# A change to a kernel

A Trainium2 kernel in Tile for eight cores. Each change is traced through the code before it is run; then its result is given, and at the end why.

## The inputs

From the reference program:

~~~python
D_MODEL = 2048
BATCH = 1
SEQ = 256
DEPTH = 1
HEAD_DIM = 128
MIX_WIDTH = D_MODEL
NSA_HEADS = MIX_WIDTH // 2 // HEAD_DIM
NSA_KV_GROUPS = 2
NSA_HPG = NSA_HEADS // NSA_KV_GROUPS
MOBA_HEADS = MIX_WIDTH // 2 // HEAD_DIM
CMP_LEN = 32
CMP_STRIDE = 16
CMP_HIDDEN = HEAD_DIM
SEL_LEN = 64
SEL_TOPK = 16
WINDOW = 512
MOBA_BLOCK = 256
MOBA_TOPK = 3
D_FF = 4 * D_MODEL
ROPE_THETA = 10000.0
EPS = 1e-6
NSA_Q_CHUNK = 64
MOBA_Q_CHUNK = 16
NSA_Q_W = NSA_HEADS * HEAD_DIM
NSA_KV_W = NSA_KV_GROUPS * HEAD_DIM
NSA_GATE_W = 3 * NSA_HEADS
MOBA_W = MOBA_HEADS * HEAD_DIM
IN_WIDTHS = (NSA_Q_W,) + (NSA_KV_W,) * 6 + (NSA_GATE_W, MOBA_W, MOBA_W, MOBA_W)
IN_COLS = sum(IN_WIDTHS)
kernel_name = 'hymba_nsa_moba_sandwich_adaln_block'
_drawn_inputs = setup_float32
def setup_float32(seed: int = 0) -> dict:
    key = jax.random.key(0)
    ks = jax.random.split(key, 18)
    nrm = lambda k, shape, s: jax.random.normal(k, shape, jnp.float32) * s
    L = DEPTH
    return {
        'x': nrm(ks[0], (BATCH, SEQ, D_MODEL), 1.0),
        'c': nrm(ks[1], (BATCH, D_MODEL), 1.0),
        'w_ada': nrm(ks[2], (L, D_MODEL, 6 * D_MODEL), 0.5 * D_MODEL ** -0.5),
        'b_ada': nrm(ks[3], (L, 6 * D_MODEL), 0.01),
        'pre_norm_mix': 1.0 + nrm(ks[4], (L, D_MODEL), 0.05),
        'post_norm_mix': 1.0 + nrm(ks[5], (L, D_MODEL), 0.05),
        'w_in': nrm(ks[6], (L, D_MODEL, IN_COLS), D_MODEL ** -0.5),
        'cmp_k_pos': nrm(ks[7], (L, CMP_LEN, HEAD_DIM), 0.1),
        'cmp_k_w1': nrm(ks[8], (L, CMP_LEN * HEAD_DIM, CMP_HIDDEN), (CMP_LEN * HEAD_DIM) ** -0.5),
        'cmp_k_w2': nrm(ks[9], (L, CMP_HIDDEN, HEAD_DIM), CMP_HIDDEN ** -0.5),
        'cmp_v_pos': nrm(ks[10], (L, CMP_LEN, HEAD_DIM), 0.1),
        'cmp_v_w1': nrm(ks[11], (L, CMP_LEN * HEAD_DIM, CMP_HIDDEN), (CMP_LEN * HEAD_DIM) ** -0.5),
        'cmp_v_w2': nrm(ks[12], (L, CMP_HIDDEN, HEAD_DIM), CMP_HIDDEN ** -0.5),
        'w_o': nrm(ks[13], (L, MIX_WIDTH, D_MODEL), MIX_WIDTH ** -0.5),
        'pre_norm_ffn': 1.0 + nrm(ks[14], (L, D_MODEL), 0.05),
        'post_norm_ffn': 1.0 + nrm(ks[15], (L, D_MODEL), 0.05),
        'w_up': nrm(ks[16], (L, D_MODEL, D_FF), D_MODEL ** -0.5),
        'w_down': nrm(ks[17], (L, D_FF, D_MODEL), D_FF ** -0.5),
    }
def setup_float32(seed=0):
    import zlib
    import numpy as np
    out = dict(_drawn_inputs(seed))
    spreads = {}
    factors = {'b_ada': 3.394,
     'pre_norm_mix': 4.004,
     'post_norm_mix': 3.463,
     'cmp_k_pos': 8.0,
     'cmp_v_pos': 9.184,
     'pre_norm_ffn': 3.57,
     'post_norm_ffn': 3.918}
    for name, (base, spread) in spreads.items():
        noise = np.random.default_rng([zlib.crc32(name.encode()), seed]).standard_normal(out[name].shape)
        drawn = base * np.exp(spread * noise) if base else spread * noise
        out[name] = __import__('jax').numpy.asarray(drawn.astype(out[name].dtype))
    for name, factor in factors.items():
        out[name] = (out[name] * factor).astype(out[name].dtype)
    return out
def setup_inputs():
    return {k: jnp.asarray(v).astype(jnp.bfloat16) for k, v in setup_float32(0).items()}
~~~

## The kernel

This version passes the check below. Parts that the changes do not touch are left out, as marked.

~~~python
import math
import ml_dtypes
import numpy as np
import concourse.bass as bass
from concourse import mybir
from concourse.libnrt import (
    TRN2_NUM_CORES_PER_NODE as NODE,
    PhysicalAddress,
    get_dma_mask_from_physical,
    logical_to_physical_core_id,
)
from concourse.kernels.custom_comms.operand import DstId, remote_transfer
BF = mybir.dt.bfloat16
F32 = mybir.dt.float32
AF = mybir.ActivationFunctionType
ALU = mybir.AluOpType
AX = mybir.AxisListType
ENG = mybir.EngineType
D = 2048
T = 256
DH = 128
EPS = 1e-6
NEG = -1e30
INV_RT_D = 1.0 / math.sqrt(D)
KV0, QM0, VM0 = 1024, 2584, 4632
def input_shard_spec():
    ax = ("core_a", "core_b", "hbm")
    return {"w_up": (None, None, ax), "w_down": (None, ax, None)}
# ... lines 29 to 39 left out
        pa = PhysicalAddress.from_phys(dst)
        out.append((d, DstId(rid=pa.rid, pnc=pa.pnc), mask))
    return out
def _tables():
# ... lines 44 to 62 left out
    cb = np.concatenate([ident, mask, cm.reshape(128, 32), tok], 1).astype(ml_dtypes.bfloat16)
    bones = (p[:, None] // 8 == p[None, :] // 8).astype(np.float32)
    return rope, role, cb, bones
def kernel(tc, ins, outs):
# ... lines 67 to 70 left out
    G = [list(range(8))]
# ... lines 72 to 75 left out
    def load(dst, src, small=False):
        h = nc.sync.dma_start(out=dst, in_=src)
        if small:
            return h
        if len(chain) >= window[0]:
            tc.add_manual_dep(h.ins, chain[-window[0]].ins.name, dep, reason="load window")
        while held:
            tc.add_manual_dep(h.ins, held.pop().ins.name, dep, reason="an exchange goes first")
        chain.append(h)
        return h
    with (
        tc.sbuf_pool(name="w", bufs=1) as wp,
        tc.sbuf_pool(name="a", bufs=1) as ap,
        tc.sbuf_pool(name="tmp", bufs=2) as tp,
        tc.sbuf_pool(name="w8", bufs=12) as w8,
        tc.psum_pool(name="pm", bufs=3) as pm,
        tc.psum_pool(name="pss", bufs=3) as ps_s,
        tc.psum_pool(name="pst", bufs=2) as ps_t,
    ):
        modall = ap.tile([128, 8, 4], F32, name="modall")
        modall2 = ap.tile([128, 8, 2], F32, name="modall2")
        modall4 = ap.tile([128, 8, 4], F32, name="modall4")
        modall3 = ap.tile([128, 8, 2], F32, name="modall3")
        kvr = ap.tile([128, 7, 272], BF, name="kvr")
        qkr = ap.tile([128, 4, 256], BF, name="qkr")
        call = ap.tile([128, 8, 32], F32, name="call")
        orx = [[ap.tile([128, 1024], BF, name=f"orx{h}{q}") for q in range(2)] for h in range(2)]
        hrx = [ap.tile([128, 8, 16, 16], BF, name=f"hrx{h}") for h in range(2)]
        drx = [[ap.tile([128, n], BF, name=f"drx{h}{q}") for q, n in enumerate(w_)]
               for h, w_ in enumerate([[1024, 1024], [1024, 512, 256, 256]])]
        frx = [ap.tile([128, 8, 256], BF, name=f"frx{h}") for h in range(2)]
        shared = [modall, modall2, modall3, modall4, kvr, qkr, call, *orx[0], *orx[1], *hrx, *drx[0], *drx[1], *frx]
# ... lines 108 to 114 left out
        def vload(dst, n, key):
            nc.sync.dma_start(out=dst[16 * n:16 * n + 16, :], in_=ins[key][0].rearrange("(k f) -> k f", k=16))
        vec1 = wp.tile([32, 128], BF, name="vec1")
        vec2 = wp.tile([48, 128], BF, name="vec2")
        x = w8.tile([128, 2, D], BF, name="w8")
# ... lines 120 to 122 left out
        cb = wp.tile([128, 304], BF, name="cb")
# ... lines 124 to 128 left out
        sel = wp.tile([128, 8, 128], BF, name="sel")
# ... lines 130 to 132 left out
        brow = wp.tile([6, 256], BF, name="brow")
        nc.sync.dma_start(out=brow[:], in_=ins["b_ada"][0].rearrange("(j c) -> j c", j=6)[:, bass.ds(pid * 256, 256)])
        wada = {}
        def load_ada(j, cuts=(0, 8, 16)):
            if cuts[0] == 0:
                wada[j] = w8.tile([128, 16, 256], BF, name="w8")
            v = ins["w_ada"][0, :, bass.ds(pid * 256 + 2048 * j, 256)].rearrange("(k p) c -> p k c", p=128)
            for a_, b_ in zip(cuts, cuts[1:]):
                load(wada[j][:, a_:b_], v[:, a_:b_])
# ... lines 142 to 145 left out
        def load_in(s, q):
            if q == 0:
                wc[s] = w8.tile([128, 16, 256], BF, name="w8")
            v = ins["w_in"][0, :, bass.ds(offs[s], 256)].rearrange("(k p) c -> p k c", p=128)
            load(wc[s][:, 8 * q:8 * q + 8], v[:, 8 * q:8 * q + 8])
        hT = w8.tile([128, 16, T], BF, name="w8")
# ... lines 152 to 155 left out
        def load_up(n, ks=(0, 8)):
            m, q = divmod(n, 2)
            if q == 0 and ks[0] == 0:
                wu.append(w8.tile([128, 16, 256], BF, name="w8"))
            ks = slice(8 * q + ks[0], 8 * q + ks[1])
            load(wu[m][:, ks], wuv[:, ks, 256 * m:256 * m + 256])
        def load_down():
            n = len(wd)
            w = w8.tile([128, 8, 512], BF, name="w8")
            wd.append(w)
            for q in range(2):
                load(w[:, 4 * q:4 * q + 4], wdv[:, 4 * q:4 * q + 4, 512 * n:512 * n + 512])
# ... lines 168 to 170 left out
        ):
            sems = iter(cc.sems)
            eps = ap.tile([128, 1], F32, name="eps")
            one = ap.tile([1, 1], BF, name="one")
            ones = ap.tile([128, 128], F32, name="ones")
            csrc = ap.tile([128, 2, 16], F32, name="csrc")
            with tc.manual_schedule(engines={ENG.DVE}):
                nc.vector.memset(eps[:], EPS)
                vpid = nc.vector.partition_id()
                vq = vpid & 3
# ... lines 181 to 184 left out
            def inv_sqrt(dst, src, plus=None):
                lg = tp.tile([128, 1], F32, name="lg")
                nc.scalar.activation(lg[:], src, AF.Ln, bias=eps[:] if plus is None else plus)
                nc.scalar.activation(dst, lg[:], AF.Exp, scale=-0.5)
            def gather(dst, src):
                sem = next(sems)
                inc = cc.remote_dma_broadcast_einops(dst, src, remote_sem=sem, repeat="R p f -> S p R f")
                cc.wait_inc(sem, inc, acquire=[dst])
            def alltoall(dst, src):
                sem = next(sems)
                inc = cc.remote_dma_broadcast_einops(dst, src, remote_sem=sem, rearrange="R (S t) f -> S (R t) f",
                                                     sizes={"t": 16})
                cc.wait_inc(sem, inc, acquire=[dst])
            ss = ap.tile([128, 3], F32, name="ss")
            rstd = ap.tile([128, 2], F32, name="rstd")
            half0, half1 = slice(0, D // 2), slice(D // 2, D)
            junk = [tp.tile([128, D], BF, name="osrc") for _ in range(2)]
            px = [(ps_s if g < 3 else pm).tile([128, 4, T], BF, name="sc" if g < 3 else "mm") for g in range(4)]
            def turn(q):
                for k in range(16):
                    nc.tensor.transpose(px[k // 4][:, k % 4, 128 * q:128 * q + 128], x[:, q, 128 * k:128 * k + 128], ident)
            with tc.manual_schedule(engines={ENG.DVE, ENG.Activation}):
                nc.scalar.activation(junk[0][:], x[:, 0], AF.Square, scale=INV_RT_D, accum_out=ss[:, 0:1])
                pv = ps_t.tile([128, 32], BF, name="pt")
                nc.tensor.transpose(pv[:], vec1[:], ident[0:32, 0:32])
                scratch = pm.tile([128, 256], F32, name="mm")
                for _ in range(15):
                    nc.tensor.matmul(scratch[:], lhsT=ident, rhs=cb[:, 0:256], start=True, stop=True)
                vt = ap.tile([128, 32], F32, name="vt")
                nc.vector.tensor_copy(vt[:], pv[:])
                pre_m = vt[:, 16:32]
                nc.vector.tensor_tensor_reduce(junk[1][:, half1], x[:, 1, half1], x[:, 1, half1], 1.0 / D, EPS,
                                               ALU.mult, ALU.add, ss[:, 2:3])
                inv_sqrt(rstd[:, 0:1], ss[:, 0:1])
                ec = ap.tile([128, 16], F32, name="ec")
                nc.scalar.activation(ec[:], vt[:, 0:16], AF.Exp, scale=-1.0)
                nc.scalar.activation(junk[1][:, half0], x[:, 1, half0], AF.Square, scale=INV_RT_D, accum_out=ss[:, 1:2])
                nc.vector.tensor_scalar(x[:, 0], x[:, 0], rstd[:, 0:1], None, op0=ALU.mult)
                turn(0)
                nc.vector.tensor_scalar(ec[:], ec[:], 1.0, None, op0=ALU.add)
                nc.vector.reciprocal(ec[:], ec[:])
                sil = ap.tile([128, 16], BF, name="sil")
                nc.vector.tensor_mul(sil[:], ec[:], vt[:, 0:16])
                inv_sqrt(rstd[:, 1:2], ss[:, 1:2], ss[:, 2:3])
                nc.vector.tensor_scalar(x[:, 1], x[:, 1], rstd[:, 1:2], None, op0=ALU.mult)
            def warm(src, widths):
                scratch = pm.tile([128, 512], F32, name="mm")
                for w_ in widths:
                    nc.tensor.matmul(scratch[:, 0:w_], lhsT=ident, rhs=src[:].rearrange("p a b -> p (a b)")[:, 0:w_],
                                     start=True, stop=True)
            def ada(j, wide=44, ks=range(16)):
                pa = ps_t.tile([128, 2, wide], F32, name="pt")
                for i in range(2):
                    for k in ks:
                        blocks(pa[:, i], j, i, [k], ks[0], ks[-1])
                return pa[:, :, 0]
            def blocks(dst, j, i, ks, first=0, last=15):
                for k in ks:
                    last_ = nc.tensor.matmul(dst, lhsT=wada[j][:, k, 128 * i:128 * i + 128],
                                     rhs=sil[:, k:k + 1].broadcast_to([128, dst.shape[1]]),
                                     start=(k == first), stop=(k == last))
                return last_
            ms1 = ap.tile([128, 4], F32, name="ms1")
            def table(s, eng):
                rt = wp.tile([128, 2, 256], F32, name=f"rtab{s}")
                eng.tensor_scalar(rt[:, 0], rope[:, 0:256], role[:, 2 * s:2 * s + 1], role[:, 2 * s + 1:2 * s + 2],
                                  op0=ALU.mult, op1=ALU.add)
                eng.tensor_scalar(rt[:, 1], rope[:, 256:512], role[:, 2 * s:2 * s + 1], None, op0=ALU.mult)
                return rt
            with tc.manual_schedule(engines={ENG.DVE, ENG.Activation}):
                pa0 = ps_t.tile([128, 3, 32], F32, name="pt")
                pa1 = ps_t.tile([128, 32], F32, name="pt")
                pbr = pm.tile([128, 2, 6], BF, name="mm")
                for i in range(2):
                    nc.tensor.transpose(pbr[:, i], brow[:, 128 * i:128 * i + 128], ident[0:6, 0:6])
                bias = ap.tile([128, 12], F32, name="bias")
                nc.vector.tensor_copy(bias[:].rearrange("p (j i) -> p i j", i=2), pbr[:])
                for i in range(2):
                    blocks(pa0[:, i], 0, i, range(16))
                turn(1)
                for ks in [range(8), range(8, 13), range(13, 16)]:
                    blocks(pa0[:, 2], 1, 0, ks)
                    got = blocks(pa1[:], 1, 1, ks)
                nc.vector.tensor_add(ms1[:, 3:4], pa1[:, 0:1], bias[:, 3:4])
                nc.vector.tensor_add(ms1[:, 0:3], pa0[:, :, 0], bias[:, 0:3])
                held.append(got)
                gather(modall[:], ms1[:])
# ... lines 272 to 276 left out
                rope = wp.tile([128, 512], F32, name="rope")
                load(rope[:], rope_d[:, :])
                role = wp.tile([128, 6], F32, name="role")
                load(role[:], role_d[bass.ds(pid, 1), :, :].rearrange("o p c -> p (o c)"), small=True)
                cpos = wp.tile([16, 128], BF, name="cpos")
                for s, n in enumerate("kv"):
                    load(cpos[8 * s:8 * s + 8, :], ins[f"cmp_{n}_pos"][0, bass.ds(quad * 8, 8), :], small=True)
                load_in(1, 0)
                load_in(1, 1)
                am = ap.tile([128, 8, 2], F32, name="am")
                nc.vector.scalar_tensor_tensor(am[:], modall[:, :, 2:4], 1.0, pre_m.rearrange("p (r i) -> p r i", i=2),
                                               op0=ALU.add, op1=ALU.mult)
                for n in range(8):
                    for k, eng in ((n + n // 4 * 4, nc.vector), (n + n // 4 * 4 + 4, nc.scalar)):
                        a_, b_ = am[:, k // 2, k % 2:k % 2 + 1], modall[:, k // 2, k % 2:k % 2 + 1]
                        src = px[k // 4][:, k % 4]
                        if eng is nc.scalar:
                            eng.activation(hT[:, k], src, AF.Identity, scale=a_, bias=b_)
                        else:
                            eng.tensor_scalar(hT[:, k], src, a_, b_, op0=ALU.mult, op1=ALU.add)
                rtab0 = table(0, nc.vector)
            rtab = {0: rtab0, 2: table(2, nc.gpsimd), 1: table(1, nc.gpsimd)}
            ys = {}
            def project(s, between=None):
                y = ap.tile([128, 2, 256], BF, name=f"prj{s}")
                ys[s] = y
                pcs = [pm.tile([128, 256], F32, name="mm") for _ in range(2)]
                order = [0, 4, 1, 2, 5, 3, 6, 7, 8, 12, 9, 10, 13, 11, 14, 15] if s == 0 else list(range(16))
                steps = [(i, k) for i in range(2) for k in order]
                if s == 0:
                    steps.sort(key=lambda step: order.index(step[1]))
                for n, (i, k) in enumerate(steps):
# ... lines 309 to 313 left out
                    half = tp.tile([128, 256], F32, name="half")
                    nc.scalar.copy(half[0:64], pc[64:128])
                    nc.scalar.copy(half[64:128], pc[0:64])
                    t1 = tp.tile([128, 256], F32, name="t1")
                    nc.vector.tensor_mul(t1[:], pc[:], rtab[s][:, 0])
# ... lines 319 to 324 left out
            def settle(r):
                if sent:
                    slot, counts, src = sent[0]
                    if counts[r]:
                        cc.wait_inc(slot, counts[r], acquire_for_writing=[src], block_collective=True)
            def arms():
                for arm in tc.SwitchCoreId([ENG.Pool], n=4 * NODE):
                    r = arm.logical % 8
                    settle(r)
                    yield arm, r
            def send(s):
                y = ys[s]
                sem, mine = next(sems), next(sems)
                for arm, r in arms():
                    if s == 0:
                        if r < 7:
                            cc.remote_dma_fused([
                                remote_transfer(dst_ids=[did], dma_engine_mask=m, remote_sem=sem.sem,
                                                src=y[:, d // 4 if r < 6 else 0], dst=kvr[:, r, 0:256])
                                for d, did, m in _routes(arm.logical, arm.node_id_4 & 1, list(range(8)), 2)], local_sem=mine)
                    else:
                        slot = (r & 1) + 2 * (s - 1)
                        cc.remote_dma_fused([
                            remote_transfer(dst_ids=[did], dma_engine_mask=m, remote_sem=sem.sem,
                                            src=y[:, d & 1], dst=qkr[:, slot])
                            for d, did, m in _routes(arm.logical, arm.node_id_4 & 1, [r & 6, r | 1], 8)], local_sem=mine)
                sent[:] = [(mine, [16 if s or r < 7 else 0 for r in range(8)], y[:])]
                cc.wait_inc(sem, 14 if s == 0 else 16, acquire=[kvr[:] if s == 0 else qkr[:, 2 * s - 2:2 * s]],
                            expected_ns=2000)
            y0 = project(0)
            send(0)
            cw1 = wp.tile([128, 2, 8, 128], BF, name="cw1")
            cw2 = wp.tile([128, 2, 128], BF, name="cw2")
            for s, n in enumerate("kv"):
                load(cw2[:, s], ins[f"cmp_{n}_w2"][0], small=True)
                v = ins[f"cmp_{n}_w1"][0, bass.ds(quad * 1024, 1024), :].rearrange("(l p) c -> p l c", p=128)
# ... lines 361 to 364 left out
            V = [ap.tile([128, 2, 128], BF, name=f"V{b}") for b in range(3)]
            def values(b, srcv):
                pvt = ps_t.tile([128, 2, 128], BF, name="pt")
                for q in range(2):
                    nc.tensor.transpose(pvt[:, q], srcv[:, 128 * q:128 * q + 128], ident)
                nc.scalar.copy(V[b][:], pvt[:])
            qn, qm = qkr[:, 3], qkr[:, 0]
            keys = [kvr[:, 2], kvr[:, 4], qkr[:, 1]]
            kc = ap.tile([128, 16], BF, name="kc")
            vc = ap.tile([16, 128], BF, name="vc")
            nm = [ap.tile([128, 4], F32, name=f"nm{h}") for h in range(2)]
            sm = [ap.tile([128, 4], F32, name=f"sm{h}") for h in range(2)]
            nm3 = ap.tile([128, 2], F32, name="nm3")
            sm3 = ap.tile([128, 2], F32, name="sm3")
            place, P, PT = {}, {}, {}
            for h in range(2):
                for b in range(4):
                    P[h, b] = ap.tile([128, 128 * (h + 1) if b < 3 else 16], BF, name=f"P{h}{b}")
                    PT[h, b] = ap.tile([128, h + 1, 128], BF, name=f"PT{h}{b}")
            def score(h, b, where):
                w = 128 * (h + 1)
                qs = slice(128 * h, 128 * h + 128)
                place[h, b] = where
                if b < 3:
                    nc.tensor.matmul(where, lhsT=(qm if b == 2 else qn)[:, qs], rhs=keys[b][:, 0:w], start=True, stop=False)
                    nc.tensor.matmul(where[:, w - 128:w], lhsT=ident, rhs=cmask, start=False, stop=True)
                else:
                    nc.tensor.matmul(where, lhsT=qn[:, qs], rhs=kc[:], start=True, stop=False)
                    nc.tensor.matmul(where, lhsT=ident, rhs=kmask[:, h], start=False, stop=True)
            def lows(dst, src):
                nc.vector.tensor_reduce(dst, src, AX.X, ALU.max, negate=True)
            def power(h, b):
                if b < 3:
                    n_, s_ = nm[h][:, b:b + 1], sm[h][:, b:b + 1]
                else:
                    n_, s_ = nm3[:, h:h + 1], sm3[:, h:h + 1]
                nc.scalar.activation(P[h, b][:], place[h, b], AF.Exp, bias=n_, accum_out=s_)
            def weigh(h, b):
                p_ = P[h, b][:]
                if b == 2:
                    nc.vector.tensor_scalar(p_, p_, sm[h][:, 2:3], None, op0=ALU.mult)
                elif b == 3:
                    nc.vector.tensor_scalar(p_, p_, sm3[:, h:h + 1], gt[:, h, 0:1], op0=ALU.mult, op1=ALU.mult)
                else:
                    nc.vector.tensor_scalar(p_, p_, sm[h][:, b:b + 1], gt[:, h, b + 1:b + 2], op0=ALU.mult, op1=ALU.mult)
            def flip(h, b, later=False):
                pT = ps_t.tile([128, h + 1, 128], BF, name="pt")
# ... lines 412 to 421 left out
                if b in (0, 2):
                    nc.scalar.copy(PT[h, b][:], pT[:])
                else:
                    nc.vector.tensor_copy(PT[h, b][:], pT[:])
            def mix(h, later=False):
                pn = ps_t.tile([128, 2, 128], F32, name="pt")
                for k in range(h + 1):
                    nc.tensor.matmul(pn[:, 1], lhsT=V[2][:, k], rhs=PT[h, 2][:, k], start=(k == 0), stop=(k == h))
                for b in range(2):
                    for k in range(h + 1):
                        nc.tensor.matmul(pn[:, 0], lhsT=V[b][:, k], rhs=PT[h, b][:, k], start=(b == 0 and k == 0), stop=False)
                nc.tensor.matmul(pn[:, 0], lhsT=vc[:], rhs=PT[h, 3][0:16, 0], start=False, stop=True)
                oT = ap.tile([128, 2, 128], BF, name=f"oT{h}")
                if later:
                    return lambda: nc.scalar.copy(oT[:], pn[:]) and oT
                nc.scalar.copy(oT[:], pn[:])
                return oT
            waiting, last_mm = [], []
            def out_proj(h, oT, osrc, n, later=False, by=None):
                pw = pm.tile([128, 512], F32, name="mm")
                for s in range(2):
                    last_mm[:] = [nc.tensor.matmul(pw[:], lhsT=oT[:, s], rhs=wo[:, s, 512 * n:512 * n + 512],
                                                   start=(s == 0), stop=(s == 1))]
                def evacuate(by=by, ship=True):
                    if not ship:
                        done = by(osrc[:, 512 * n:512 * n + 512], pw[:])
                    elif n % 2:
                        done = nc.scalar.copy(osrc[:, 512 * n:512 * n + 512], pw[:])
                        alltoall(orx[h][n // 2][:], osrc[:, 1024 * (n // 2):1024 * (n // 2) + 1024])
                    elif by is not None:
                        done = by(osrc[:, 512 * n:512 * n + 512], pw[:])
                    else:
                        done = nc.vector.tensor_copy(osrc[:, 512 * n:512 * n + 512], pw[:])
                    return done
                if later:
                    waiting.append(evacuate)
                else:
                    return evacuate()
            wo = w8.tile([128, 2, D], BF, name="w8")
            def load_wo(s, q=None):
                cols = slice(0, D) if q is None else slice(1024 * q, 1024 * q + 1024)
                load(wo[:, s, cols], ins["w_o"][0, bass.ds(pid * 128 + 1024 * s, 128), cols])
            ms2 = ap.tile([128, 2], F32, name="ms2")
            ms4 = ap.tile([128, 4], F32, name="ms4")
            vt2 = ap.tile([128, 48], F32, name="vt2")
            post_m, pre_f, post_f = (vt2[:, 16 * n:16 * n + 16].rearrange("p (r i) -> p r i", i=2) for n in range(3))
            def rows(va, vb, name, copy=nc.scalar.copy):
                wide = ap.tile([128, 2, 16, 8], BF, name=name + "w")
                for i in range(2):
                    nc.vector.tensor_mul(wide[:, i], va[:, :, i].unsqueeze(1).broadcast_to([128, 16, 8]),
                                         vb[:, :, i].unsqueeze(1).broadcast_to([128, 16, 8]))
                yield
                pr_ = ps_t.tile([128, 2, 128], BF, name="pt")
                for i in range(2):
                    nc.tensor.transpose(pr_[:, i], wide[:, i].rearrange("p t c -> p (t c)"), ident)
                r_ = ap.tile([128, 256], F32, name=name)
                copy(r_[:], pr_[:].rearrange("p i f -> p (i f)"))
                yield r_
            def fold(parts, pf=None, only=None):
                if pf is None:
                    pf = ps_s.tile([128, 256], F32, name="sc")
                cols = [p_[:, 256 * c:256 * c + 256] for p_ in parts for c in range(p_.shape[1] // 256)]
                for c in only or range(8):
                    nc.tensor.matmul(pf[:], lhsT=sel[:, c], rhs=cols[c], start=(c == 0), stop=(c == 7))
                return pf
            def sumsq(src, name):
                jk = tp.tile([128, 256], F32, name="jk")
                sq = ap.tile([128, 1], F32, name=name)
                nc.scalar.activation(jk[:], src, AF.Square, scale=INV_RT_D, accum_out=sq[:])
                return sq
            def across(sq, name):
                pq = ps_t.tile([128, 1], F32, name="pt")
                nc.tensor.matmul(pq[:], lhsT=bones[:], rhs=sq[:], start=True, stop=True)
                rs = ap.tile([128, 1], F32, name=name)
                inv_sqrt(rs[:], pq[:])
                return rs
            af = ap.tile([128, 8, 2], F32, name="af")
            x2 = [ap.tile([128, 256], F32, name=f"x2{h}") for h in range(2)]
            st = [ap.tile([128, 4], F32, name=f"st{h}") for h in range(2)]
            pfs = {}
            def own_square(h):
                jk = tp.tile([128, 256], F32, name="jk")
                nc.scalar.activation(jk[:], xown[:, h], AF.Square, scale=INV_RT_D, accum_out=st[h][:, 3:4])
            def post(h):
                if h:
                    fold(orx[h], pfs[h], range(4, 8))
                pf = pfs[h]
                jk = tp.tile([128, 256], F32, name="jk")
                nc.scalar.activation(jk[:], pf[:], AF.Square, scale=INV_RT_D, accum_out=st[h][:, 0:1])
                u = tp.tile([128, 256], F32, name="pn")
                nc.vector.tensor_mul(u[:], pf[:], gpm[:])
                yield
                jk2 = tp.tile([128, 256], F32, name="jk2")
                nc.vector.tensor_tensor_reduce(jk2[:], u[:], xown[:, h], 2.0 / D, 0.0, ALU.mult, ALU.add, st[h][:, 1:2])
                jk = tp.tile([128, 256], F32, name="jk")
                nc.scalar.activation(jk[:], u[:], AF.Square, scale=INV_RT_D, accum_out=st[h][:, 2:3])
                pq = pm.tile([128, 4], F32, name="mm")
                nc.tensor.matmul(pq[:], lhsT=bones[:], rhs=st[h][:], start=True, stop=True)
                yield
                r1 = ap.tile([128, 1], F32, name=f"r1{h}")
                st2 = {h: ap.tile([128, 2], F32, name=f"sq{h}")}
                lg = tp.tile([128, 1], F32, name="lg")
                nc.scalar.activation(lg[:], pq[:, 0:1], AF.Ln, bias=eps[:])
                nc.scalar.copy(st2[h][:], pq[:, 1::2])
                nc.scalar.activation(r1[:], lg[:], AF.Exp, scale=-0.5)
                m = ap.tile([128, 2], F32, name=f"m{h}")
                nc.scalar.activation(m[:, 0:1], pq[:, 2:3], AF.Identity, scale=r1[:], bias=st2[h][:, 0:1])
                nc.scalar.activation(m[:, 1:2], m[:, 0:1], AF.Relu, scale=r1[:], bias=st2[h][:, 1:2])
                r2 = ap.tile([128, 1], F32, name=f"r2{h}")
                inv_sqrt(r2[:], m[:, 1:2])
                nc.vector.scalar_tensor_tensor(x2[h][:], u[:], r1[:], xown[:, h], op0=ALU.mult, op1=ALU.add)
                yield
                ub = tp.tile([128, 256], BF, name="u")
                nc.vector.tensor_scalar(ub[:], x2[h][:], r2[:], None, op0=ALU.mult)
                yield
                pu = ps_t.tile([128, 2, 16, 8], BF, name="pt")
                for i in range(2):
                    nc.tensor.transpose(pu[:, i].rearrange("p t c -> p (t c)"), ub[:, 128 * i:128 * i + 128], ident)
                v1 = tp.tile([128, 8, 2, 16], F32, name="v1")
                hsrc = ap.tile([128, 8, 2, 16], BF, name=f"hsrc{h}")
                nc.vector.tensor_mul(v1[:], pu[:].rearrange("p i t c -> p c i t"),
                                     af[:].unsqueeze(3).broadcast_to([128, 8, 2, 16]))
                done = nc.vector.tensor_add(hsrc[:], v1[:], modall4[:, :, 0:2].unsqueeze(3).broadcast_to([128, 8, 2, 16]))
                gather(hrx[h][:].rearrange("p r k t -> p r (k t)"), hsrc[:].rearrange("p c i t -> p (c i t)"))
                yield done
            def busy(n):
                warm(hT, [512] * n)
            fT = [ap.tile([128, 8, 128], BF, name=f"fT{h}") for h in range(2)]
# ... lines 550 to 552 left out
            def up(h, m, between={}, wait=False, ks=range(16)):
                if m % 4 == 0 and ks[0] == 0:
                    pus[h, m // 4] = pm.tile([128, 4, 128], F32, name="mm")
                pu = pus[h, m // 4]
                for k in ks:
                    for stage in between.get(k, ()):
                        sent1[:] = [next(stage)]
                    nc.tensor.matmul(pu[:, m % 4].rearrange("p (r t) -> p r t", r=8),
                                     lhsT=wu[m // 2][:, k, 128 * (m % 2):128 * (m % 2) + 128], rhs=hrx[h][:, :, k],
                                     start=(m % 4 == 0 and k == 0), stop=(m % 4 == 3 and k == 15))
                if m % 4 == 3 and ks[-1] == 15 and not wait:
                    square(h, m)
            def square(h, m):
                rl = tp.tile([128, 4, 128], F32, name="rl")
                nc.scalar.activation(rl[:], pus[h, m // 4][:], AF.Relu)
                nc.vector.tensor_mul(fT[h][:, m - 3:m + 1], rl[:], rl[:])
            hands = tc.manual_schedule(engines={ENG.DVE, ENG.Activation})
            with hands:
                held.append(project(2))
                send(2)
                mine3 = ap.tile([128, 3], BF, name="mine3")
                nc.vector.tensor_copy(mine3[:], ident[:, bass.ds(vpid * 3, 3)])
                load_wo(0, 0)
                load_wo(0, 1)
                for n, key in enumerate(["post_norm_mix", "pre_norm_ffn", "post_norm_ffn"]):
                    vload(vec2, n, key)
                pp = pm.tile([128, 16], BF, name="mm")
                nc.tensor.transpose(pp[:], cpos[:], ident[0:16, 0:16])
                posT = ap.tile([128, 2, 8], BF, name="posT")
                nc.vector.tensor_copy(posT[:], pp[:].rearrange("p (s l) -> p s l", s=2))
                blk = ap.tile([128, 2, 8, 15], BF, name="blk")
                win = kvr[:, 0:2, bass.ds(vq * 8, 240)].rearrange("p s (i l) -> p s l i", l=16)[:, :, 0:8, :]
                yq = project(1, lambda: nc.vector.tensor_add(blk[:], win, posT[:].unsqueeze(3).broadcast_to([128, 2, 8, 15])))
                pk = pm.tile([128, 2, 16], F32, name="mm")
# ... lines 587 to 589 left out
                held.append(got)
                nc.scalar.copy(csrc[:, :, 0:15], pk[:, :, 0:15])
                gather(call[:], csrc[:].rearrange("p s i -> p (s i)"))
                send(1)
                load_wo(1, 0)
                s0 = ps_s.tile([128, 288], F32, name="sc")
                s1 = ps_s.tile([128, 2, 256], F32, name="sc")
                s2 = ps_s.tile([128, 384], F32, name="sc")
# ... lines 598 to 601 left out
                pg = pm.tile([128, 2, 4], F32, name="mm")
# ... lines 603 to 608 left out
                gt = ap.tile([128, 2, 4], F32, name="gt")
                hid = ap.tile([128, 32], F32, name="hid")
                eh = ap.tile([128, 32], F32, name="eh")
                hb = ap.tile([128, 2, 16], BF, name="hb")
                lows(nm[0][:, 0:2], s0[:, 0:256].rearrange("p (b k) -> p b k", b=2))
                power(0, 0)
                nc.scalar.activation(gt[:, :, 0:3], pg[:, :, 0:3], AF.Exp, scale=-1.0)
                nc.vector.tensor_reduce(hid[:], call[:, bass.ds(vg, 4), :].rearrange("p r f -> p f r"), AX.X, ALU.add)
                nc.scalar.activation(eh[:], hid[:], AF.Exp, scale=-1.0)
                held.append(yq)
                load_wo(1, 1)
                load_ada(2)
                bones = wp.tile([128, 128], F32, name="bones")
                load(bones[:], bones_d[:, :], small=True)
                xown = wp.tile([128, 2, 256], BF, name="xown")
# ... lines 624 to 628 left out
                lows(nm[1][:, 0:2], s1[:])
                nc.vector.tensor_scalar(eh[:], eh[:], 1.0, None, op0=ALU.add)
                nc.vector.reciprocal(eh[:], eh[:])
                nc.vector.tensor_mul(hb[:].rearrange("p s i -> p (s i)"), eh[:], hid[:])
                nc.vector.tensor_scalar(gt[:, :, 0:3], gt[:, :, 0:3], 1.0, None, op0=ALU.add)
                nc.vector.reciprocal(gt[:, :, 0:3], gt[:, :, 0:3])
                power(1, 0)
                pcv = pm.tile([128, 256], F32, name="mm")
                nc.tensor.matmul(pcv[:, 0:16], lhsT=cw2[:, 0], rhs=hb[:, 0], start=True, stop=True)
                nc.tensor.matmul(pcv[0:16, 128:256], lhsT=hb[:, 1], rhs=cw2[:, 1], start=True, stop=True)
                def norm(h, b):
                    nc.vector.reciprocal(sm[h][:, b:b + 1], sm[h][:, b:b + 1])
                    weigh(h, b)
                def norm3(h):
                    nc.vector.tensor_scalar(sm3[:, h:h + 1], sm3[:, h:h + 1], 1e-30, None, op0=ALU.max)
                    nc.vector.reciprocal(sm3[:, h:h + 1], sm3[:, h:h + 1])
                    weigh(h, 3)
                nc.vector.tensor_copy(kc[:], pcv[:, 0:16])
                nc.scalar.copy(vc[:], pcv[0:16, 128:256])
                score(0, 2, s2[:, 0:128])
                score(1, 2, s2[:, 128:384])
# ... lines 650 to 654 left out
                lows(nm3[:], s0[:, 256:288].rearrange("p (h i) -> p h i", h=2))
                nc.vector.tensor_scalar(nm3[:], nm3[:], 1e20, None, op0=ALU.min)
                power(0, 3)
                flip(0, 0)
# ... lines 659 to 671 left out
                pv2 = pm.tile([128, 48], BF, name="mm")
# ... lines 673 to 678 left out
                osrc = [tp.tile([128, D], BF, name="osrc") for _ in range(2)]
# ... lines 680 to 688 left out
                weigh(1, 2)
                out_proj(0, oT0, osrc[0], 3)
                flip(1, 3)
                held.append(nc.vector.tensor_add(ms2[:], ada(2), bias[:, 4:6]))
                load_ada(4, (4, 8, 16))
                load_up(0)
                load_up(1)
                gather(modall2[:], ms2[:])
                flip(1, 2)
                for h in range(2):
                    pfs[h] = ps_s.tile([128, 256], F32, name="sc")
                fold(orx[0], pfs[0], range(4))
                own_square(0)
                own_square(1)
                oT1 = mix(1)
                gpms = rows(modall2, post_m, "gpm", nc.vector.tensor_copy)
                next(gpms)
                p0, p1 = post(0), post(1)
                nc.vector.tensor_add(ms4[:, 0:2], ada(3), bias[:, 6:8])
                fold(orx[0], pfs[0], range(4, 8))
                gpm = next(gpms)
                next(p0)
                out_proj(1, oT1, osrc[1], 0, later=True)
                out_proj(1, oT1, osrc[1], 1, later=True)
                next(p0)
                for evacuate in waiting:
                    evacuate(nc.vector.tensor_copy, False)
                held.append(nc.vector.tensor_add(ms4[:, 2:4], ada(4), bias[:, 8:10]))
                gather(modall4[:], ms4[:])
                alltoall(orx[1][0][:], osrc[1][:, 0:1024])
                load_up(2)
                next(p0)
                next(p0)
                out_proj(1, oT1, osrc[1], 2, by=nc.scalar.copy)
                nc.vector.scalar_tensor_tensor(af[:], modall4[:, :, 2:4], 1.0, pre_f, op0=ALU.add, op1=ALU.mult)
                next(p0)
                held.append(out_proj(1, oT1, osrc[1], 3))
                for n in range(3, 7):
                    load_up(n)
                busy(4)
                fold(orx[1], pfs[1], range(4))
                up(0, 0)
                next(p1)
                up(0, 1)
                up(0, 2, {8: [p1]})
                next(p1)
                next(p1)
                up(0, 3, wait=True)
                up(0, 4, ks=lo)
                up(0, 5, {2: [p1]}, ks=lo)
                square(0, 3)
                up(0, 4, ks=hi)
                up(0, 5, ks=hi)
                up(0, 6, ks=lo)
                up(0, 7, ks=lo)
            load_up(7, (0, 4))
            held.append(sent1[0])
            load_up(7, (4, 8))
            for _ in range(4):
                load_down()
            for h, m in [(1, 0), (1, 1), (1, 2), (1, 3), (0, 6), (0, 7), (1, 4), (1, 5), (1, 6), (1, 7)]:
                up(h, m, ks=hi if h == 0 else range(16))
            load_ada(5)
            dsrc = [tp.tile([128, D], BF, name="osrc") for h in range(2)]
            def down(h, n, between=()):
                if h == 1 and n == 3:
                    for i in range(2):
                        pd = pm.tile([128, 256], F32, name="mm")
                        c = 1536 + 256 * i
                        for m in range(8):
                            nc.tensor.matmul(pd[:], lhsT=fT[h][:, m], rhs=wd[n][:, m, 256 * i:256 * i + 256],
                                             start=(m == 0), stop=(m == 7))
                        (nc.scalar.copy if i else nc.vector.tensor_copy)(dsrc[h][:, c:c + 256], pd[:])
                        alltoall(drx[h][2 + i][:], dsrc[h][:, c:c + 256])
                    return
                pd = pm.tile([128, 512], F32, name="mm")
                for m in range(8):
                    if m == 4:
                        for stage in between:
                            next(stage)
                    nc.tensor.matmul(pd[:], lhsT=fT[h][:, m], rhs=wd[n][:, m], start=(m == 0), stop=(m == 7))
                to = dsrc[h][:, 512 * n:512 * n + 512]
                if n == 3:
                    nc.vector.tensor_copy(to[:, 0:256], pd[:, 0:256])
                    done = nc.scalar.copy(to[:, 256:512], pd[:, 256:512])
                else:
                    done = nc.scalar.copy(to, pd[:]) if n % 2 else nc.vector.tensor_copy(to, pd[:])
                if h == 1 and n >= 2:
                    alltoall(drx[h][n - 1][:], to)
# ... lines 778 to 780 left out
            def final(h):
                pf = fold(drx[h])
                sq = sumsq(pf[:], f"sd{h}")
                yield
                r3 = across(sq, f"r3{h}")
                yield
                t_ = tp.tile([128, 256], F32, name="pn")
                nc.vector.tensor_mul(t_[:], pf[:], gpf[:])
                fsrc = ap.tile([128, 256], BF, name=f"fsrc{h}")
                nc.vector.scalar_tensor_tensor(fsrc[:], t_[:], r3[:], x2[h][:], op0=ALU.mult, op1=ALU.add)
                yield
                sem = next(sems)
                mine = next(sems)
                for arm, r in arms():
                    cc.remote_dma_fused([
# ... lines 796 to 803 left out
                nc.sync.dma_start(
                    out=out[0, 128 * h:128 * h + 128, :].rearrange("(r t) (c f) -> (t c) r f", r=8, c=8),
                    in_=frx[h][:])
                yield
            ms3 = ap.tile([128, 2], F32, name="ms3")
            f0, f1 = final(0), final(1)
            with tc.manual_schedule(engines={ENG.DVE, ENG.Activation}):
                for n in range(4):
                    down(0, n)
                nc.vector.tensor_add(ms3[:], ada(5), bias[:, 10:12])
                gather(modall3[:], ms3[:])
                gpfs = rows(modall3, post_f, "gpf")
                down(1, 0)
                next(gpfs)
                next(f0)
                gpf = next(gpfs)
                down(1, 1, [f0, f0, f0])
                down(1, 2)
                down(1, 3)
                next(f1)
                next(f1)
                next(f1)
                next(f1)
~~~

## The check

Each version is built for the chip and then run in the instruction-level simulator with its race detector on. The run must end, and the outputs must be finite and agree with the reference within bounds. A version can fail by a data race, a semaphore race, a deadlock, NaN or inf, wrong values, a read of memory that it has not written, or a refusal by the build. The simulator fills memory that was never written with NaN and refuses most reads of bytes that still belong to an earlier tile. Tile gives a tile its slot at its first write; tiles of one tag take their slots in the order in which the code first writes them, while other ready work may be reordered; a deadlock over slots is found when the kernel is built.

## Change 1, to the kernel above

~~~diff
--- before.py
+++ after.py
@@ -232,6 +232,11 @@
                 for w_ in widths:
                     nc.tensor.matmul(scratch[:, 0:w_], lhsT=ident, rhs=src[:].rearrange("p a b -> p (a b)")[:, 0:w_],
                                      start=True, stop=True)
+            def ada_halves(j):
+                pa = ps_t.tile([128, 2, 44], F32, name="pt")
+                for i in range(2):
+                    blocks(pa[:, i], j, i, range(16))
+                    yield pa[:, :, 0]
             def ada(j, wide=44, ks=range(16)):
                 pa = ps_t.tile([128, 2, wide], F32, name="pt")
                 for i in range(2):
@@ -506,10 +511,13 @@
                 if h:
                     fold(orx[h], pfs[h], range(4, 8))
                 pf = pfs[h]
+                u = tp.tile([128, 256], F32, name="pn")
                 jk = tp.tile([128, 256], F32, name="jk")
-                nc.scalar.activation(jk[:], pf[:], AF.Square, scale=INV_RT_D, accum_out=st[h][:, 0:1])
-                u = tp.tile([128, 256], F32, name="pn")
+                if h == 0:
+                    nc.scalar.activation(jk[:], pf[:], AF.Square, scale=INV_RT_D, accum_out=st[h][:, 0:1])
                 nc.vector.tensor_mul(u[:], pf[:], gpm[:])
+                if h:
+                    nc.vector.tensor_tensor_reduce(jk[:], pf[:], pf[:], 1.0 / D, 0.0, ALU.mult, ALU.add, st[h][:, 0:1])
                 yield
                 jk2 = tp.tile([128, 256], F32, name="jk2")
                 nc.vector.tensor_tensor_reduce(jk2[:], u[:], xown[:, h], 2.0 / D, 0.0, ALU.mult, ALU.add, st[h][:, 1:2])
@@ -519,16 +527,21 @@
                 nc.tensor.matmul(pq[:], lhsT=bones[:], rhs=st[h][:], start=True, stop=True)
                 yield
                 r1 = ap.tile([128, 1], F32, name=f"r1{h}")
-                st2 = {h: ap.tile([128, 2], F32, name=f"sq{h}")}
                 lg = tp.tile([128, 1], F32, name="lg")
+                for n, evacuate in enumerate([] if h else waiting):
+                    evacuate(nc.scalar.copy if n else nc.vector.tensor_copy, False)
                 nc.scalar.activation(lg[:], pq[:, 0:1], AF.Ln, bias=eps[:])
-                nc.scalar.copy(st2[h][:], pq[:, 1::2])
                 nc.scalar.activation(r1[:], lg[:], AF.Exp, scale=-0.5)
+                sq = ap.tile([128, 3], F32, name=f"sq{h}")
+                nc.vector.tensor_copy(sq[:], pq[:, 1:4])
+                lim = ap.tile([128, 2], F32, name=f"lim{h}")
+                nc.vector.tensor_scalar(lim[:, 0:1], sq[:, 2:3], -1.0, None, op0=ALU.mult)
+                nc.vector.tensor_scalar(lim[:, 1:2], sq[:, 2:3], EPS, None, op0=ALU.add)
                 m = ap.tile([128, 2], F32, name=f"m{h}")
-                nc.scalar.activation(m[:, 0:1], pq[:, 2:3], AF.Identity, scale=r1[:], bias=st2[h][:, 0:1])
-                nc.scalar.activation(m[:, 1:2], m[:, 0:1], AF.Relu, scale=r1[:], bias=st2[h][:, 1:2])
+                nc.vector.tensor_scalar(m[:, 0:1], sq[:, 1:2], r1[:], sq[:, 0:1], op0=ALU.mult, op1=ALU.add)
+                nc.vector.tensor_scalar(m[:, 1:2], m[:, 0:1], r1[:], lim[:, 0:1], op0=ALU.mult, op1=ALU.max)
                 r2 = ap.tile([128, 1], F32, name=f"r2{h}")
-                inv_sqrt(r2[:], m[:, 1:2])
+                inv_sqrt(r2[:], m[:, 1:2], lim[:, 1:2])
                 nc.vector.scalar_tensor_tensor(x2[h][:], u[:], r1[:], xown[:, h], op0=ALU.mult, op1=ALU.add)
                 yield
                 ub = tp.tile([128, 256], BF, name="u")
@@ -704,25 +717,26 @@
                 gpms = rows(modall2, post_m, "gpm", nc.vector.tensor_copy)
                 next(gpms)
                 p0, p1 = post(0), post(1)
-                nc.vector.tensor_add(ms4[:, 0:2], ada(3), bias[:, 6:8])
+                a3 = ada_halves(3)
+                next(a3)
                 fold(orx[0], pfs[0], range(4, 8))
                 gpm = next(gpms)
                 next(p0)
+                nc.vector.tensor_add(ms4[:, 0:2], next(a3), bias[:, 6:8])
                 out_proj(1, oT1, osrc[1], 0, later=True)
                 out_proj(1, oT1, osrc[1], 1, later=True)
                 next(p0)
-                for evacuate in waiting:
-                    evacuate(nc.vector.tensor_copy, False)
+                next(p0)
                 held.append(nc.vector.tensor_add(ms4[:, 2:4], ada(4), bias[:, 8:10]))
                 gather(modall4[:], ms4[:])
                 alltoall(orx[1][0][:], osrc[1][:, 0:1024])
-                load_up(2)
-                next(p0)
+                load_up(2, (0, 4))
                 next(p0)
                 out_proj(1, oT1, osrc[1], 2, by=nc.scalar.copy)
                 nc.vector.scalar_tensor_tensor(af[:], modall4[:, :, 2:4], 1.0, pre_f, op0=ALU.add, op1=ALU.mult)
                 next(p0)
                 held.append(out_proj(1, oT1, osrc[1], 3))
+                load_up(2, (4, 8))
                 for n in range(3, 7):
                     load_up(n)
                 busy(4)
@@ -741,9 +755,8 @@
                 up(0, 5, ks=hi)
                 up(0, 6, ks=lo)
                 up(0, 7, ks=lo)
-            load_up(7, (0, 4))
             held.append(sent1[0])
-            load_up(7, (4, 8))
+            load_up(7)
             for _ in range(4):
                 load_down()
             for h, m in [(1, 0), (1, 1), (1, 2), (1, 3), (0, 6), (0, 7), (1, 4), (1, 5), (1, 6), (1, 7)]:
~~~

### Trace

1. The hunks in order:
 - New generator `ada_halves(j)`: one "pt" tile [128,2,44] F32 (352 bytes, one bank), with 16 matmuls per half and a yield after each half.
 - `post`, first stage: `u` (tag "pn") is requested before `jk`. For h = 1 the square of `pf` moves from ScalarE to `nc.vector.tensor_tensor_reduce(jk[:], pf[:], pf[:], ...)`.
 - `post`, third stage: `st2` becomes `sq` [128,3], `lim` [128,2] is new, the `m` sums move to VectorE, and for h = 0 the `waiting` evacuations run here.
 - Main body: `ada(3)` is split around a fold, `next(gpms)` and `next(p0)`. The third `next(p0)` moves ahead of `ada(4)`. `load_up(2)` is split into (0,4) and (4,8).
 - Tail: `load_up(7)` is issued as one load after `held.append(sent1[0])`.

2. `ada_halves`: does the second half destroy the first? `blocks(pa[:, 0], 3, 0, range(16))` runs with start at k=0 and stop at k=15. The half with i=1 then starts and clears the written-bits of the whole bank. The Trainium skill's page "PSUM — Partial Sum Buffer" says such a start clears bits and not data, and the first half receives no further matmul. Its 44 columns remain readable. The first yielded view is dropped. The second `next(a3)` yields `pa[:, :, 0]` with both halves written, and only that one is read, by the add into `ms4[:, 0:2]`. Closed.

3. "pt" slots, two of them. The order of first writes is: `pn` of `mix(1)`, the a3 tile, then `pr_` in `next(gpms)`. The a3 tile stays open while `pr_` needs a slot, and `pr_` can have the slot of `pn`, whose reader is `nc.scalar.copy(oT[:], pn[:])`. That copy stands earlier in ScalarE order and needs only the mix. `pr_` is released by a VectorE copy into `gpm`. The next VectorE work is `u` in `next(p0)`, then the `ms4` add, which needs a3's second half and no further "pt" slot. `ada(4)` comes afterwards. No circular wait forms.

4. Generator counts for `post`: there are five yields. Before, p0 advanced 1, 2, then 3, 4, then 5. After, it advances 1, 2, 3, then 4 before `out_proj(1, oT1, osrc[1], 2, ...)`, and 5 after `af`. The fifth stage reads `af` and `modall4`, and both are produced before it. p1 advances once directly, once at k=8 of `up(0, 2)`, twice directly, and once in `up(0, 5, {2: [p1]}, ks=lo)`, which makes five. `sent1[0]` is therefore still the final `done`.

5. Evacuations inside stage 3. At the third `next(p0)`, `waiting` holds two closures: n=0 goes to VectorE and n=1 to ScalarE. For h = 1 the list is `[]`, so neither runs twice. With `ship=False` each calls `by(osrc[:, 512 * n:512 * n + 512], pw[:])`, which covers columns 0:512 and 512:1024. The later `alltoall(orx[1][0][:], osrc[1][:, 0:1024])` reads exactly these. "mm" has three slots, holding two `pw` tiles and `pq`. All are released by stage 3 itself, and none of its instructions needs a fourth. `Ln` on ScalarE stands behind the n=1 copy, which waits only for `out_proj` matmuls already written. No deadlock.

6. Arithmetic of stage 3. `sq` takes `pq[:, 1:4]`: the cross term, the square of `u`, and the square of `xown`. The old code had m0 = pq2·r1 + pq1 and m1 = relu(m0·r1 + pq3), followed by EPS in the logarithm. The new m0 = `sq[:, 1:2]`·r1 + `sq[:, 0:1]` matches. The new m1 = max(m0·r1, −pq3), and `inv_sqrt(r2[:], m[:, 1:2], lim[:, 1:2])` adds pq3 + EPS, which gives the same value. All the pointer scalars are F32, `lim` is fully written before it is read, and `r1` comes from ScalarE through a tile that Tile tracks. ScalarE reads `pq[:, 0:1]` while VectorE reads `pq[:, 1:4]` in one bank, and Tile serializes a same-bank pair of two engines. Values are equal.

7. Loads. `load_up(2, (0, 4))` has m=1, q=0, ks[0]=0, so it appends a tile and loads k 0:4. `load_up(2, (4, 8))` has ks[0]=4, appends nothing and loads k 4:8 of `wu[1]`. `load_up(3)` has q=1 and fills 8:16, so `up(0, 2)` and `up(0, 3)` find all 16. `load_up(7)` fills `wu[3]` 8:16. `held` entries attach to later loads, and each is an instruction already traced, so the edges point backward. The window edges likewise point to earlier loads. Closed.

8. The square for h = 1: where does `pf` live, and is each operand legal? The lines are `pfs[h] = ps_s.tile([128, 256], F32, name="sc")`, then `pf = pfs[h]`, then `nc.vector.tensor_tensor_reduce(jk[:], pf[:], pf[:], 1.0 / D, 0.0, ALU.mult, ALU.add, st[h][:, 0:1])`. `ps_s` is `tc.psum_pool(name="pss", bufs=3)`, so both tensor inputs are PSUM operands on VectorE. The PSUM page of the Trainium skill states that a VectorE instruction may take at most one tensor input from PSUM. With two, trn2 reads the second as zeros and reports no error. Pointer scalars are exempt, but here both are [128,256] tensors.

9. Is there an escape because both inputs are the same address? The rule counts inputs, not addresses, and the exemptions named are pointer scalars and the MATCH_VALUE_LOAD pairs. The other two-input VectorE lines in `post` pair `pf` with `gpm` and `u` with `xown`, so each has an SBUF partner. The earlier reduce over `x[:, 1, half1]` is SBUF twice. This line alone breaks the rule, and it is reached for certain at the first `next(p1)`, because `if h:` is true for h = 1.

10. Consequence if the line were run as the chip does: the product is zero, so `st[1][:, 0:1]` = 0 and `pq[:, 0:1]` = 0. Then `r1` = (1e-6)^-0.5 = 1000, which is far from the true value, and `x2[1]` is wrong but finite. If the operand rule is enforced when the instruction is created, the kernel never gets that far.

11. Weighing. Slots, generator counts, loads and the rewritten sums all close. The certain fault is the VectorE instruction with two PSUM tensor inputs. A refusal of an operand pairing that the hardware rules forbid would be met first. Failing that, tokens of the second half would carry wrong values. The pages do not say whether the builder enforces the rule; because it is a static property of the operands with listed exemptions, refusal is the likelier form. The forecast is a refusal by the build, with wrong values as the second possibility.

Verdict before the run: the build refuses it (chance of passing: 10 in 100).

### Result

The version was refused by the build.

~~~text
AssertionError: custom_op TENSOR_TENSOR_REDUCE: in0 and in1 are both PSUM; copy one to SBUF first
~~~

## Trying a fix

Step 8 found this fault. The `in0` and `in1` of the message's `TENSOR_TENSOR_REDUCE` are the two `pf[:]` inputs that change 1 added under `if h:`. One SBUF copy, read as both inputs, keeps the square on VectorE and needs no new tag.

~~~diff
--- before.py
+++ after.py
@@ -518,5 +518,7 @@
                 nc.vector.tensor_mul(u[:], pf[:], gpm[:])
                 if h:
-                    nc.vector.tensor_tensor_reduce(jk[:], pf[:], pf[:], 1.0 / D, 0.0, ALU.mult, ALU.add, st[h][:, 0:1])
+                    flat = tp.tile([128, 256], F32, name="jk2")
+                    nc.vector.tensor_copy(flat[:], pf[:])
+                    nc.vector.tensor_tensor_reduce(jk[:], flat[:], flat[:], 1.0 / D, 0.0, ALU.mult, ALU.add, st[h][:, 0:1])
                 yield
                 jk2 = tp.tile([128, 256], F32, name="jk2")
~~~

The copy has one PSUM input and the reduce has none, the same form as the passing reduce over `x[:, 1, half1]`. The tag "jk2" keeps its two slots and its size of 256 F32, so SBUF use does not grow, and its tiles are written and read in VectorE order. The remaining risk is a fault that the refusal hid, in the reordered stages of `post`, the split `ada(3)` or the moved loads. The trace closed these, so a pass is likely. Chance of passing: 85 in 100.

The patched version passed the check.

The patched version passed, so the copy cures the refused operand pair and exposes no second fault. It was not run on a chip. The square stays on VectorE, as the change intended, and the rest of the change is untouched. The cost is one more VectorE instruction for h = 1 and one more tile of the tag "jk2". The printed lines show no other place to mend.

## Why change 1 failed

The rule that decides is that a VectorE instruction may take at most one tensor input from PSUM. It comes from the build's message and from the Trainium skill's page "PSUM — Partial Sum Buffer". Before the change this square was a ScalarE activation with `pf` as its single tensor input, and `nc.vector.tensor_mul(u[:], pf[:], gpm[:])` had an SBUF partner, so the rule was kept.

On a chip. The build refuses this version, so no program exists and nothing reaches a chip.

The trace in hindsight. The forecast was right. Step 8 decided it, by following `pf` to its pool, and step 9 closed the same-tile escape. Step 11 left open whether the builder enforces the rule; the message settles that it does for this instruction.

Step 3's order of first writes to "pt" holds: the first `next(gpms)` stands before a3, but `pr_` is written only at the second, after `next(a3)`. Step 9's list of the other two-input VectorE lines in `post` is incomplete: the last stage also multiplies `pu`, a PSUM tile, with `af` and adds `v1` to `modall4`. Each of these has an SBUF partner too, so its conclusion holds.

Recounted and holding: p1's five advances, `load_up(2)` covering k 0:8 of `wu[1]`, the `m` sums, and `r1` = 1000 for a zero square. Step 10's numbers were not run. The patched version's pass agrees with steps 2 to 7, whose hunks it keeps, though no run tested any of them alone.

To carry over. When a VectorE instruction with two tensor inputs is added, or takes over work from ScalarE, trace each tensor input to its pool, since at most one may be in PSUM: a square written as a product of one PSUM tile with itself has two PSUM inputs, which the build refused here.
